# A change to a kernel

A Trainium2 kernel in raw Bass. Each change is traced through the code before it is run; then its result is given, and at the end why.

## The inputs

From the reference program:

~~~python
D_MODEL = 1024
BATCH = 1
SEQ = 512
DEPTH = 1
CHUNK = 64
Q_BLOCK = 128
N_HEADS = 8
HEAD_DIM = 64
ATTN_WIDTH = N_HEADS * 2 * HEAD_DIM
POOL_WINDOWS = (2, 4, 8, 16)
POOL_GROUP = 128
N_POOL_GROUPS = len(POOL_WINDOWS)
POOL_WIDTH = N_POOL_GROUPS * POOL_GROUP
IN_WIDTH = 3 * ATTN_WIDTH + POOL_WIDTH
N_BRANCHES = 2
N_BUCKETS = 32
MAX_DISTANCE = 128
MEM_LEN = 256
X_HEADS = 4
X_HEAD_DIM = D_MODEL // X_HEADS
N_EXPERTS = 32
TOP_K = 4
D_FF = D_MODEL
SWIGLU_ALPHA = 1.702
SWIGLU_LIMIT = 7.0
MOE_BLOCK = 128
EPS = 1e-6
kernel_name = "hybrid_diffattn_pool_moe_chunk_causal"
_drawn_inputs = setup_inputs
def setup_inputs(seed: int = 0) -> dict:
    key = jax.random.key(seed)
    ks = iter(jax.random.split(key, 40))
    L = DEPTH
    f32 = jnp.float32
    def nrm(shape, scale):
        return jax.random.normal(next(ks), shape, f32) * scale
    def gain(shape):
        return 1.0 + nrm(shape, 0.05)
    return {
        "x": nrm((BATCH, SEQ, D_MODEL), 1.0),
        "mem": nrm((BATCH, MEM_LEN, D_MODEL), 1.0),
        "norm_mix_g": gain((L, D_MODEL)),
        "w_in": nrm((L, D_MODEL, IN_WIDTH), D_MODEL ** -0.5),
        "lambda_q1": nrm((L, HEAD_DIM), 0.1),
        "lambda_k1": nrm((L, HEAD_DIM), 0.1),
        "lambda_q2": nrm((L, HEAD_DIM), 0.1),
        "lambda_k2": nrm((L, HEAD_DIM), 0.1),
        "rel_bias": nrm((N_BUCKETS, N_HEADS), 0.5),
        "subln_g": gain((L, 2 * HEAD_DIM)),
        "w_attn_up": nrm((L, ATTN_WIDTH, D_MODEL), ATTN_WIDTH ** -0.5),
        "pool_mix": nrm((L, N_POOL_GROUPS, POOL_GROUP, POOL_GROUP), POOL_GROUP ** -0.5),
        "pool_scale": 1.0 + nrm((L, POOL_WIDTH), 0.1),
        "w_pool_up": nrm((L, POOL_WIDTH, D_MODEL), POOL_WIDTH ** -0.5),
        "w_gate": nrm((L, D_MODEL, N_BRANCHES * D_MODEL), D_MODEL ** -0.5),
        "b_gate": nrm((L, N_BRANCHES * D_MODEL), 0.1),
        "w_out": nrm((L, D_MODEL, D_MODEL), D_MODEL ** -0.5),
        "norm_x_g": gain((L, D_MODEL)),
        "norm_mem_g": gain((L, D_MODEL)),
        "w_xq": nrm((L, D_MODEL, D_MODEL), D_MODEL ** -0.5),
        "w_xkv": nrm((L, D_MODEL, 2 * D_MODEL), D_MODEL ** -0.5),
        "w_xo": nrm((L, D_MODEL, D_MODEL), D_MODEL ** -0.5),
        "norm_ffn_g": gain((L, D_MODEL)),
        "w_router": nrm((L, D_MODEL, N_EXPERTS), D_MODEL ** -0.5),
        "b_router": nrm((L, N_EXPERTS), 0.01),
        "w_gu": nrm((L, N_EXPERTS, D_MODEL, 2 * D_FF), D_MODEL ** -0.5),
        "b_gu": nrm((L, N_EXPERTS, 2 * D_FF), 0.01),
        "w_down": nrm((L, N_EXPERTS, D_FF, D_MODEL), D_FF ** -0.5),
        "b_down": nrm((L, N_EXPERTS, D_MODEL), 0.01),
        "final_norm_g": gain((D_MODEL,)),
    }
def setup_inputs(seed=0):
    import zlib
    import numpy as np
    out = dict(_drawn_inputs(seed))
    spreads = {}
    factors = {'norm_x_g': 4.396, 'b_gu': 8.0, 'b_down': 8.0}
    for name, (base, spread) in spreads.items():
        noise = np.random.default_rng([zlib.crc32(name.encode()), seed]).standard_normal(out[name].shape)
        drawn = base * np.exp(spread * noise) if base else spread * noise
        out[name] = __import__('jax').numpy.asarray(drawn.astype(out[name].dtype))
    for name, factor in factors.items():
        out[name] = (out[name] * factor).astype(out[name].dtype)
    return out
~~~

## The kernel

This version passes the check below. Parts that the changes do not touch are left out, as marked.

~~~python
import math
from contextlib import ExitStack
import concourse.bass as bass
from concourse import mybir
from concourse.alu_op_type import AluOpType as ALU
F32 = mybir.dt.float32
F32R = mybir.dt.float32r
BF16 = mybir.dt.bfloat16
I32 = mybir.dt.int32
U32 = mybir.dt.uint32
ACT = mybir.ActivationFunctionType
AX = mybir.AxisListType
P = 128
D = 1024
KT = D // P
T = 512
TT = T // P
HEADS = 8
HD = 64
WINDOWS = (2, 4, 8, 16)
PAD = 16
CHUNK = 64
MEM = 256
# ... lines 24 to 26 left out
CAP = 96
EXTRA = T * TOPK // CAP
BLOCKS = E + EXTRA + 1
EPS = 1e-6
LAM_INIT = 0.8 - 0.6 * math.exp(0.0)
RELW = 640
NEG = -1e30
LIMIT = 7.0
ALPHA = 1.702
RING = 4
RAWS = 6
FIRST = 3
QTS = (0, 3, 1, 2)
# ... lines 40 to 48 stand in the diff
class Chunk:
    def __init__(self, name, c, index, first_unit, units, emptier, order):
        self.name, self.c, self.index = name, c, index
        self.first_unit, self.units = first_unit, units
        self.end_unit = first_unit + units
        self.emptier = emptier
# ... lines 55 to 61 stand in the diff
            chunks.append(Chunk(name, c, len(chunks), unit, units, emptier, emptied[emptier]))
            unit += units
            emptied[emptier] += 1
    return chunks, unit
# ... lines 66 to 71 stand in the diff
    n = abs(rel)
    large = min(8 + sum(n * n >= 64 * 2 ** j for j in range(1, 9)), 15)
    return (16 if rel > 0 else 0) + (n if n < 8 else large)
# ... lines 75 to 84 left out
def vec_column(name):
    at = 0
    for n, rows in VEC_ROWS:
        if n == name:
            return at
        at += rows
    raise KeyError(name)
def build(nc, A, out):
    with ExitStack() as ctx:
        def at(name, kb, shape, dt=F32):
            return nc.alloc_sbuf_tensor_at(name, shape, dt, offset=SB0 + int(kb * KB))
        small_at = [204 * KB]
        def small(name, shape, dt=F32):
            size = 4 if dt != BF16 else 2
            for n in shape[1:]:
                size *= n
            here = small_at[0]
            small_at[0] += (size + 31) // 32 * 32
            assert SB0 + small_at[0] <= 229344, name
            return nc.alloc_sbuf_tensor_at(name, shape, dt, offset=SB0 + here)
        def sem(name):
            return ctx.enter_context(nc.semaphore(name))
# ... lines 107 to 109 left out
        whi = at("whi", 32, [P, RING, UW], F32R)
        wlo = at("wlo", 64, [P, RING, UW], F32R)
        hThi = at("hThi", 96, [P, KT, T], F32R)
        hTlo = at("hTlo", 112, [P, KT, T], F32R)
# ... lines 114 to 121 left out
        hfT = at("hfT", 112, [P, KT, T])
        x_raw = at("x_raw", 128, [P, TT, D])
# ... lines 124 to 130 stand in the diff
        X = at("X", 160, [P, TT, D])
        kxT = at("kxT", 128, [P, KT, MEM])
# ... lines 133 to 137 left out
        relbias = at("relbias", 184, [P, 2, T])
        zexp = at("zexp", 188, [P, 2, 2, T])
        wts = at("wts", 196, [P, 2, T])
        wtsT = at("wtsT", 200, [P, 2, 4, P])
# ... lines 142 to 172 left out
        ident = small("ident", [P, P])
        ones = small("ones", [P, P], BF16)
        lower = small("lower", [P, P], BF16)
        vecT = small("vecT", [P, 53])
# ... lines 177 to 186 stand in the diff
        def later(name, shape, dt=F32):
            size = 4 if dt != BF16 else 2
# ... lines 189 to 238 left out
        relrow = at("relrow", 147, [P, E, HEADS])
        first16 = at("first16", 198.5, [P, 4, PAD])
        poolw = at("poolw", 200, [P, 4, P])
        ps = ctx.enter_context(nc.psum_tensor("ps", [P, 8, 512], F32))
# ... lines 243 to 247 left out
        hi_done, lo_done, unit_used = sem("hi_done"), sem("lo_done"), sem("unit_used")
        act_emptied, dve_emptied = sem("act_emptied"), sem("dve_emptied")
        x_in = [sem(f"x_in{t}") for t in range(TT)]
        vecs_in, lam_in, rel_in, first_in, poolw_in, mem_in, x_again, wr_in = (
            sem(n) for n in ("vecs_in", "lam_in", "rel_in", "first_in", "poolw_in", "mem_in", "x_again", "wr_in"))
        gains_in, braw_in = sem("gains_in"), sem("braw_in")
        const_step, const_ready = sem("const_step"), sem("const_ready")
        chain = sem("chain")
        vec_ps, vec_ready = sem("vec_ps"), sem("vec_ready")
        sq_done, norm_ready, turned, turn_hi, turn_lo = (
            sem(n) for n in ("sq_done", "norm_ready", "turned", "turn_hi", "turn_lo"))
        lam_dots, lam_exp = sem("lam_dots"), sem("lam_exp")
        biasrep_ready, biasrep_out = sem("biasrep_ready"), sem("biasrep_out")
        bias_in, bias_masked = sem("bias_in"), sem("bias_masked")
        pool_ready, pool_ps, mix_ready, mix_hi, mix_lo = (
            sem(n) for n in ("pool_ready", "pool_ps", "mix_ready", "mix_hi", "mix_lo"))
# ... lines 264 to 270 stand in the diff
        bias3_ready, hf_ready, hf_stored, hfT_ps, hfT_ready = (
            sem(n) for n in ("bias3_ready", "hf_ready", "hf_stored", "hfT_ps", "hfT_ready"))
        rl_ps, top_sub, top_exp, chosen_ready, rank_ps, count_ps, dest_ready, ctl_ready = (
            sem(n) for n in ("rl_ps", "top_sub", "top_exp", "chosen_ready", "rank_ps", "count_ps", "dest_ready",
                             "ctl_ready"))
        table_zeroed, table_filled, table_in = sem("table_zeroed"), sem("table_filled"), sem("table_in")
        late_const = sem("late_const")
        out_first, xo_first = sem("out_first"), sem("xo_first")
        rlT_ps, rlT_ready = sem("rlT_ps"), sem("rlT_ready")
        first_sel_ready, first_ps, first_ready = sem("first_sel_ready"), sem("first_ps"), sem("first_ready")
        zeros_ready = sem("zeros_ready")
# ... lines 282 to 286 left out
        glu_ready, gu_read, sig_ready, t_ready, hid_ready, a_turned, a_hi, a_ready = (
            sem(n) for n in ("glu_ready", "gu_read", "sig_ready", "t_ready", "hid_ready", "a_turned",
                             "a_hi", "a_ready"))
        rows_zeroed, ycur_ready, gate_ready = sem("rows_zeroed"), sem("ycur_ready"), sem("gate_ready")
        y_copied, y_added, moe_done = sem("y_copied"), sem("y_added"), sem("moe_done")
        part_in = [sem(f"part_in{t}") for t in range(TT)]
        fin_sq, fin_ready, out_stored = sem("fin_sq"), sem("fin_ready"), sem("out_stored")
# ... lines 294 to 296 left out
        W = {"q": (A["w_in"][0], 0), "k": (A["w_in"][0], D), "v": (A["w_in"][0], 2 * D), "u": (A["w_in"][0], 3 * D),
             "g0": (A["w_gate"][0], 0), "ya": (A["w_attn_up"][0], 0), "g1": (A["w_gate"][0], D),
             "yb": (A["w_pool_up"][0], 0), "xk": (A["w_xkv"][0], 0), "xv": (A["w_xkv"][0], D),
# ... lines 300 to 306 stand in the diff
            dense_loads = DENSE_UNITS // RING if m % RAWS < RING else 0
            return 16 * (dense_loads + m // RAWS + 1)
        @block.sync
        def _(sp):
# ... lines 311 to 313 left out
            def dense_unit(u):
                ch, half = UNITS[u]
                w, col = W[ch.name]
# ... lines 317 to 319 left out
                dst = raw[:, u % RING, :].rearrange("p (k n) -> p k n", k=4)
# ... lines 321 to 365 left out
        def _(pool):
# ... lines 367 to 369 left out
            pool.wait_ge(const_step, 2)
# ... lines 371 to 374 left out
            pool.dma_start(relrow[:, :, :].rearrange("p b h -> p (b h)"), A["rel_bias"].rearrange(
                "(a b) h -> a (b h)", a=1).broadcast_to([P, E * HEADS])).then_inc(rel_in, 16)
            for n, name in enumerate(("lambda_q1", "lambda_k1", "lambda_q2", "lambda_k2")):
                pool.dma_start(lamrow[:, n, :], A[name][0:1, :].broadcast_to([P, HD])).then_inc(lam_in, 16)
            pool.dma_start(first16[:, :, :].rearrange("p g t -> p (g t)"), A["first_means"].broadcast_to([P, 4 * PAD])
                           ).then_inc(first_in, 16)
# ... lines 381 to 386 stand in the diff
            pool.wait_ge(biasrep_ready, len(BUCKET_RUNS))
# ... lines 388 to 400 stand in the diff
            pool.wait_ge(mix_hi, 4)
            for t in range(MEM // P):
                pool.dma_start(mem_raw[:, t, :], A["mem"][0, t * P:(t + 1) * P, :]).then_inc(mem_in, 16)
            pool.wait_ge(unit_used, OF["xv"][-1].end_unit)
# ... lines 405 to 410 left out
            pool.dma_start(gain_ffn[:, :], A["norm_ffn_g"][0:1, :].broadcast_to([P, D])).then_inc(gains_in, 16)
# ... lines 412 to 427 left out
                   allow_small_or_imprecise_dtypes=True).then_inc(late_const, 1)
            g.iota(iota_s[:, :], [[1, CAP]], base=0, channel_multiplier=0,
# ... lines 430 to 439 stand in the diff
            def gather(block_column, copied, turned_before):
                pool.wait_ge(table_in, 16)
# ... lines 442 to 445 left out
                pool.wait_ge(idx_copied, copied)
                g.indirect_dma_start(out=xg[:, :], out_offset=None, in_=hf_rows,
# ... lines 448 to 454 stand in the diff
            def add_rows(block_column, ready, before=None):
                if before is not None:
# ... lines 457 to 463 left out
                g.indirect_dma_start(out=moe_rows, out_offset=bass.IndirectOffsetOnAxis(ap=ycur[:, 0:1], axis=0),
                                     in_=ybuf[:, :], in_offset=None, compute_op=ALU.add).then_inc(y_added, 16)
# ... lines 466 to 523 left out
        def _(act):
            s = nc.scalar
            prepared = [0]
            def prep(u):
                act.wait_ge(raw_landed[u % RING], landed(u))
                if u >= RING:
                    act.wait_ge(unit_used, u - RING + 1)
                s.activation(whi[:, u % RING, :], raw[:, u % RING, :], ACT.Copy).then_inc(hi_done, 1)
            def prep_to(end):
                while prepared[0] < min(end, DENSE_UNITS + RING):
                    prep(prepared[0])
                    prepared[0] += 1
# ... lines 536 to 545 left out
            def read_chunk(ch, tile, last=4, extra=None, held_back=0):
                act.wait_ge(unit_used, ch.end_unit)
                if extra:
                    act.wait_ge(*extra)
                for i in range(last):
                    ins = tile(i, ps[:, ch.bank + i, :])
                ins.then_inc(act_emptied, 1)
                prep_to(ch.end_unit + RING - held_back)
# ... lines 554 to 557 left out
            for t in range(TT):
# ... lines 559 to 561 left out
                s.activation(junk0[:, :], x_raw[:, t, :], ACT.Square, accum_out=stat[:, NORM_X, t:t + 1]
                             ).then_inc(sq_done, 1)
            prep_to(2)
            act.wait_ge(vec_ready, 1)
            turn_evac(0, OF["u"][0].bank, hThi, vec_column("norm_mix_g"))
# ... lines 567 to 587 stand in the diff
                    kb = QTS[st % TT] + 1
# ... lines 589 to 607 stand in the diff
            act.dma_start(moe_rows[T:, :], zeros[0:CAP, :]).then_inc(rows_zeroed, 16)
# ... lines 609 to 619 stand in the diff
            act.wait_ge(mem_in, 16 * (MEM // P))
            act.wait_ge(rows_zeroed, 16 * (TT + 2))
            squares(NORM_MEM, range(MEM // P), lambda t: mem_raw[:, t, :], junk_mem[:, :])
            def gate1_evac(ch):
                read_chunk(ch, lambda i, b: s.activation(
                    gate1[:, 4 * ch.c + i, :], b, ACT.Sigmoid,
                    bias=vecT[:, bg + 8 + 4 * ch.c + i:bg + 8 + 4 * ch.c + i + 1]))
            gate1_evac(OF["g1"][0])
            mg = vec_column("norm_mem_g")
            for k in range(KT):
                act.wait_ge(turned, KT + k // 2 * 2 + 2)
                s.activation(mThi[:, k, :], ps[:, OF["mt"][0].bank + k // 2, k % 2 * MEM:(k % 2 + 1) * MEM], ACT.Copy,
                             scale=vecT[:, mg + k:mg + k + 1]).then_inc(turn_hi, 1)
# ... lines 633 to 755 left out
        def _(dve):
# ... lines 757 to 759 left out
            def link(ins):
                links[0] += 1
                ins.then_inc(chain, 1)
                dve.wait_ge(chain, links[0])
            def prep_to(end):
                while prepared[0] < min(end, DENSE_UNITS + RING):
                    u = prepared[0]
                    dve.wait_ge(hi_done, u + 1)
                    v_.tensor_tensor(wlo[:, u % RING, :], raw[:, u % RING, :], whi[:, u % RING, :].bitcast(F32),
                                     ALU.subtract).then_inc(lo_done, 1)
                    prepared[0] += 1
            def rstd(sums, width):
                n = sums.shape[-1]
                y, t = newton[:, 0, 0:n], newton[:, 1, 0:n]
                link(v_.tensor_scalar(sums, sums, 1.0 / width, EPS, ALU.mult, ALU.add))
                link(v_.tensor_scalar(y.bitcast(I32), sums.bitcast(I32), -0.5, float(0x5F3759DF), ALU.mult, ALU.add))
                for step in range(3):
                    link(v_.scalar_tensor_tensor(out=t, in0=y, scalar=-0.5, in1=y, op0=ALU.mult, op1=ALU.mult))
                    link(v_.tensor_tensor(t, t, sums, ALU.mult))
                    link(v_.scalar_tensor_tensor(out=sums if step == 2 else y, in0=t, scalar=1.5, in1=y, op0=ALU.add,
                                                 op1=ALU.mult))
            def norm(which, tiles, dst, src):
                dve.wait_ge(sq_done, SQ_BEFORE[which] + tiles[-1] + 1)
                rstd(stat[:, which, tiles[0]:tiles[-1] + 1], D)
                for t in tiles:
                    v_.tensor_scalar(dst(t), src(t), stat[:, which, t:t + 1], None, ALU.mult).then_inc(norm_ready, 1)
            def turn_evac(turn, base, hi, lo, gcol, ks=range(KT)):
                for k in ks:
                    dve.wait_ge(turn_hi, KT * turn + k + 1)
                    v_.scalar_tensor_tensor(out=lo[:, k, :], in0=ps[:, (base + k) % 8, :], scalar=vecT[:, gcol + k:gcol + k + 1],
                                            in1=hi[:, k, :].bitcast(F32), op0=ALU.mult, op1=ALU.subtract
                                            ).then_inc(turn_lo, 1)
# ... lines 792 to 798 stand in the diff
            prep_to(2)
            turn_evac(0, OF["u"][0].bank, hThi, hTlo, vec_column("norm_mix_g"), range(KT // 2, KT))
# ... lines 801 to 815 left out
            for g, w in enumerate(WINDOWS):
# ... lines 817 to 831 left out
                link(v_.scalar_tensor_tensor(out=mixT[:, g, :], in0=padded[cur][:, PAD:], scalar=1.0 / w,
                                             in1=padded[0][:, PAD:], op0=ALU.mult, op1=ALU.subtract))
                link(v_.tensor_tensor(tmp[:, PAD:2 * PAD], padded[cur][:, PAD:2 * PAD], first16[:, g, :], ALU.mult))
# ... lines 835 to 841 stand in the diff
                v_.tensor_scalar(mixT[:, g, :], ps[:, OF["pm"][0].bank + g, :], vecT[:, pcol + g:pcol + g + 1], None,
# ... lines 843 to 894 stand in the diff
                    ins = v_.tensor_tensor(c, ps[:, ch.bank + i, :], c, ALU.mult)
                ins.then_inc(dve_emptied, 1)
                prep_to(ch.end_unit + RING)
            dve.wait_ge(dve_emptied, OF["ya"][-1].emptied)
# ... lines 899 to 1125 left out
            for t in range(0, TT, 2):
                dve.wait_ge(sq_done, 3 * TT + 2 + t + 2)
                rstd(stat[:, NORM_OUT, t:t + 2], D)
                for tt in (t, t + 1):
                    v_.scalar_tensor_tensor(out=fin[:, tt, :], in0=X[:, tt, :],
                                            scalar=stat[:, NORM_OUT, tt:tt + 1], in1=gain_out[:, :],
                                            op0=ALU.mult, op1=ALU.mult).then_inc(fin_ready, 1)
        @block.tensor
        def _(pe):
            t_ = nc.tensor
            def split_product(dst, first, second, start, stop):
                t_.matmul(dst, first[0], second[0], start=start, stop=False)
# ... lines 1138 to 1144 stand in the diff
                free_banks(ch)
                kts = 4 * ch.units
                for half in range(ch.units):
                    u = ch.first_unit + half
                    if ready:
                        pe.wait_ge(ready[0], ready[1][half])
                    pe.wait_ge(lo_done, u + 1)
                    for kk in range(4):
                        k = 4 * half + kk
                        for i in range(tiles):
                            if feature_major:
                                col = kk * 512 + i * P
                                first = (whi[:, u % RING, col:col + P], wlo[:, u % RING, col:col + P])
                                second = (act_hi[:, k, 0:n], act_lo[:, k, 0:n])
                                dst = ps[:, ch.bank + i, 0:n]
                            else:
                                first = (act_hi[:, k, i * P:(i + 1) * P], act_lo[:, k, i * P:(i + 1) * P])
                                second = (whi[:, u % RING, kk * 512:kk * 512 + 512],
                                          wlo[:, u % RING, kk * 512:kk * 512 + 512])
                                dst = ps[:, ch.bank + i, :]
                            mm = split_product(dst, first, second, k == 0, k == kts - 1)
                    mm.then_inc(unit_used, 1)
            def dense_by_tokens(chunks, act_hi, act_lo, first_done):
                for half, ch in enumerate(chunks):
                    free_banks(ch)
                    for c in range(2):
                        for j in range(2):
# ... lines 1172 to 1174 left out
                            for kk in range(4):
                                k = 4 * j + kk
                                for i in range(2):
                                    tok_ = slice((2 * half + i) * P, (2 * half + i + 1) * P)
                                    mm = split_product(
# ... lines 1180 to 1186 left out
            def turn(base, src, ready, before, done, second=None):
                for pair in range(2):
                    for k0 in (0, KT // 2):
                        if pair == 0 and k0 and second is not None:
                            pe.wait_ge(*second)
                        for t in (2 * pair, 2 * pair + 1):
                            pe.wait_ge(ready, before + t + 1)
                            for k in range(k0, k0 + KT // 2):
                                tr = t_.transpose(ps[:, (base + k) % 8, t * P:(t + 1) * P],
                                                  src[t][:, k * P:(k + 1) * P], ident[:, :])
                                if t == TT - 1:
                                    tr.then_inc(done, 1)
            pe.wait_ge(const_ready, 2)
            pe.wait_ge(vecs_in, 16 * len(VEC_ROWS))
            t_.transpose(ps[:, 6, 0:53], vecs[:, :], ident[0:53, 0:53]).then_inc(vec_ps, 1)
            pe.wait_ge(vec_ready, 1)
            turn(OF["u"][0].bank, [x_raw[:, t, :] for t in range(TT)], norm_ready, 0, turned)
# ... lines 1204 to 1265 stand in the diff
            for t in range(MEM // P):
                pe.wait_ge(norm_ready, TT + t + 1)
                for k in range(KT):
                    tr = t_.transpose(ps[:, mt.bank + k // 2, k % 2 * MEM + t * P:k % 2 * MEM + (t + 1) * P],
                                      mem_raw[:, t, k * P:(k + 1) * P], ident[:, :])
                    if t == MEM // P - 1:
                        tr.then_inc(turned, 1)
# ... lines 1273 to 1287 left out
            def cross_logits(st):
                h, qt = st // TT, st % TT
# ... lines 1290 to 1325 left out
            ROUTER, TURNED = OF["xo"][0].bank, OF["xo"][0].bank + 1
# ... lines 1327 to 1443 left out
~~~

## The check

Each version is built for the chip and then run in the instruction-level simulator with its race detector on. The run must end, and the outputs must be finite and agree with the reference within bounds. A version can fail by a data race, a semaphore race, a deadlock, NaN or inf, wrong values, a read of memory that it has not written, or a refusal by the build. The simulator fills memory that was never written with NaN and refuses most reads of bytes that still belong to an earlier tile.

## Change 1, to the kernel above

~~~diff
--- before.py
+++ after.py
@@ -40,9 +40,10 @@
 UW = 2048
 KB = 1024
 SB0 = 16512
-GROUPS = [("u", 1, 2, "dve"), ("q", 2, 2, "act"), ("k", 2, 2, "act"), ("v", 2, 2, "act"),
+GROUPS = [("u", 1, 2, "dve"), ("q", 1, 2, "act"), ("k", 1, 2, "act"), ("v", 1, 2, "act"),
           ("pm", 1, 0, "dve"),
-          ("g0", 2, 2, "act"), ("ya", 2, 2, "dve"), ("g1", 1, 2, "act"), ("mt", 1, 0, "dve"),
+          ("q", 1, 2, "fill"), ("k", 1, 2, "fill"), ("v", 1, 2, "fill"),
+          ("g0", 2, 2, "fill"), ("ya", 2, 2, "dve"), ("g1", 1, 2, "act"), ("mt", 1, 0, "dve"),
           ("g1", 1, 2, "act"), ("yb", 2, 1, "dve"),
           ("xk", 2, 2, "act"), ("xv", 2, 2, "act"), ("out", 2, 2, "dve"), ("xq", 2, 2, "act"),
           ("xo", 2, 2, "dve")]
@@ -55,7 +56,7 @@
         self.emptied = order + 1
         self.bank = 4 * (index % 2)
 def plan_chunks():
-    chunks, unit, emptied = [], 0, {"act": 0, "dve": 0}
+    chunks, unit, emptied = [], 0, {"act": 0, "dve": 0, "fill": 0}
     for name, n, units, emptier in GROUPS:
         for _ in range(n):
             c = sum(ch.name == name for ch in chunks)
@@ -66,6 +67,17 @@
 CHUNKS, DENSE_UNITS = plan_chunks()
 assert DENSE_UNITS % RING == 0
 OF = {name: [c for c in CHUNKS if c.name == name] for name, *_ in GROUPS}
+FILL = OF["q"][1:] + OF["k"][1:] + OF["v"][1:] + OF["g0"]
+TILE_MMS = 3 * KT
+CHUNK_MMS = 4 * TILE_MMS
+STEPS = HEADS * TT
+def filled(it):
+    if it >= STEPS + 2:
+        return CHUNK_MMS * len(FILL)
+    return min(17 * max(min(it + 1, 17), 0) + 9 * max(it - 16, 0), CHUNK_MMS * len(FILL))
+def unit_filled(u):
+    n = u - FILL[0].first_unit
+    return CHUNK_MMS * (n // 2) + (3 * TILE_MMS + TILE_MMS // 2 if n % 2 == 0 else CHUNK_MMS)
 VEC_ROWS = (("norm_mix_g", 8), ("norm_x_g", 8), ("norm_mem_g", 8), ("norm_ffn_g", 8), ("b_gate", 16),
             ("pool_scale", 4), ("subln_g", 1))
 def bucket(rel):
@@ -124,7 +136,7 @@
         qa = at("qa", 128, [P, HEADS, T])
         branch = at("branch", 128, [P, KT, T])
         kT = at("kT", 144, [P, HEADS, T])
-        v = at("v", 160, [P, TT, D])
+        v = at("v", 160, [P, HEADS, TT, P])
         aThi = at("aThi", 144, [P, HEADS, T], F32R)
         aTlo = at("aTlo", 160, [P, HEADS, T], F32R)
         gate1 = at("gate1", 144, [P, KT, T])
@@ -177,10 +189,13 @@
         wr = small("wr", [P, KT, E])
         stat = small("stat", [P, 5, 4])
         lam4 = small("lam4", [P, 8])
-        att = small("att", [P, 2, 8])
+        att = small("att", [P, 8, 8])
         asq = small("asq", [P, P])
         ssa = small("ssa", [P, HEADS * TT])
-        newton = small("newton", [P, 2, HEADS * TT])
+        newton = small("newton", [P, 2, 4])
+        aeps = small("aeps", [P, HEADS * TT])
+        ascale = small("ascale", [P, HEADS * TT])
+        mhalf = small("mhalf", [P, 1])
         gsub = lam4[:, 5:6]
         xst = small("xst", [P, 4, 4])
         late = [196 * KB]
@@ -264,7 +279,11 @@
         logits_ps, z_ready, neg_ready, exp_ready, w_ready, wT_ps, wT_ready, av_ps, av_read, asq_ready = (
             sem(n) for n in ("logits_ps", "z_ready", "neg_ready", "exp_ready", "w_ready", "wT_ps", "wT_ready",
                              "av_ps", "av_read", "asq_ready"))
-        a_normed, aT_ps, aT_hi, aT_lo = (sem(n) for n in ("a_normed", "aT_ps", "aT_hi", "aT_lo"))
+        asum_ready = sem("asum_ready")
+        aeps_ready, ascale_ready, aT_ps, aT_hi, aT_lo = (
+            sem(n) for n in ("aeps_ready", "ascale_ready", "aT_ps", "aT_hi", "aT_lo"))
+        tile_filled, tile_emptied, gate0_ready = sem("tile_filled"), sem("tile_emptied"), sem("gate0_ready")
+        rel_negated = sem("rel_negated")
         merged_f, merged_h, merged_l = sem("merged_f"), sem("merged_h"), sem("merged_l")
         xl_ps, xneg, xexp, xp_ready, xpT_ps, xpT_ready, xo_ps, xo_hi, xo_lo = (
             sem(n) for n in ("xl_ps", "xneg", "xexp", "xp_ready", "xpT_ps", "xpT_ready", "xo_ps", "xo_hi", "xo_lo"))
@@ -300,7 +319,6 @@
              "out": (A["w_out"][0], 0), "xq": (A["w_xq"][0], 0), "xo": (A["w_xo"][0], 0)}
         UNITS = [(ch, h) for ch in CHUNKS for h in range(ch.units)]
         MAIN, TAIL = DENSE_UNITS - 4, DENSE_UNITS
-        STEPS = HEADS * TT
         def landed(u):
             return 16 * (u // RING + 1)
         def moe_landed(m):
@@ -381,6 +399,8 @@
             pool.dma_start(poolw[:, :, :], A["pool_mix"][0].rearrange("g c d -> c g d")).then_inc(poolw_in, 16)
             pool.dma_start(wr[:, :, :], A["w_router"][0].rearrange("(k p) e -> p k e", p=P)).then_inc(wr_in, 16)
             pool.wait_ge(rel_in, 16)
+            g.tensor_scalar(relrow[:, :, :], relrow[:, :, :], -1.0, None, ALU.mult).then_inc(rel_negated, 1)
+            pool.wait_ge(rel_negated, 1)
             for b, c0, c1 in BUCKET_RUNS:
                 g.tensor_copy(biasrep[:, :, c0:c1], relrow[:, b, :].unsqueeze(2).broadcast_to([P, HEADS, c1 - c0])
                               ).then_inc(biasrep_ready, 1)
@@ -388,13 +408,35 @@
             pool.dma_start(bias_rows.rearrange("h p c -> p h c"), biasrep[:, :, :]).then_inc(biasrep_out, 16)
             pool.wait_ge(biasrep_out, 16)
             pool.wait_ge(sq_done, TT)
-            for h in range(HEADS):
-                if h >= 2:
-                    pool.wait_ge(z_ready, 2 * TT * (h - 1))
+            def load_bias(h):
                 src = bass.AP(tensor=bias_rows.tensor, offset=h * P * RELW + P - 1, ap=[[RELW - 1, P], [1, T]])
                 pool.dma_start(relbias[:, h % 2, :], src).then_inc(bias_in, 16)
+            def mask_bias(h):
                 pool.wait_ge(bias_in, 16 * (h + 1))
-                g.memset(relbias[0:CHUNK, h % 2, T - CHUNK:T], NEG).then_inc(bias_masked, 1)
+                g.memset(relbias[0:CHUNK, h % 2, T - CHUNK:T], -NEG).then_inc(bias_masked, 1)
+            g.memset(mhalf[:, :], -0.5).then_inc(const_step, 1)
+            pool.wait_ge(const_step, 3)
+            load_bias(0)
+            mask_bias(0)
+            load_bias(1)
+            mask_bias(1)
+            for st in range(STEPS):
+                pool.wait_ge(exp_ready, 2 * st + 2)
+                g.tensor_scalar(aeps[:, st:st + 1], att[:, st % 8, 4:5], att[:, st % 8, 4:5], 2 * HD * EPS, ALU.mult,
+                                ALU.mult).then_inc(aeps_ready, 1)
+                pool.wait_ge(aeps_ready, st + 1)
+                pool.wait_ge(asq_ready, st + 1)
+                g.tensor_tensor(aeps[:, st:st + 1], aeps[:, st:st + 1], ssa[:, st:st + 1], ALU.add
+                                ).then_inc(asum_ready, 1)
+                pool.wait_ge(asum_ready, st + 1)
+                g.tensor_tensor(ascale[:, st:st + 1], aeps[:, st:st + 1], mhalf[:, :], ALU.pow
+                                ).then_inc(ascale_ready, 1)
+                h = (st + 3) // TT + 1
+                if st % TT == 1 and h < HEADS:
+                    pool.wait_ge(z_ready, 2 * TT * (h - 1))
+                    load_bias(h)
+                if st % TT == 3 and h < HEADS:
+                    mask_bias(h)
             pool.wait_ge(av_ps, STEPS)
             g.memset(zeros[:, :], 0.0).then_inc(zeros_ready, 1)
             pool.wait_ge(mix_lo, 4)
@@ -430,10 +472,10 @@
                    allow_small_or_imprecise_dtypes=True).then_inc(late_const, 1)
             g.memset(pick[:, :], 1.0).then_inc(const_step, 1)
             for n in range(3):
-                pool.wait_ge(const_step, 4 + n)
+                pool.wait_ge(const_step, 5 + n)
                 g.affine_select(out=pick[E * n:E * n + E, :], in_=pick[E * n:E * n + E, :], compare_op=ALU.is_equal,
                                 fill=0.0, base=0, pattern=[[-1, E]], channel_multiplier=1).then_inc(const_step, 1)
-            pool.wait_ge(const_step, 7)
+            pool.wait_ge(const_step, 8)
             pool.wait_ge(late_const, 7)
             pool.dma_start(slot_table.rearrange("(s b) a -> s (b a)", b=BLOCKS), empty[:, :, :].rearrange("s b a -> s (b a)")
                            ).then_inc(table_zeroed, 16)
@@ -448,7 +490,7 @@
                                      in_offset=bass.IndirectOffsetOnAxis(ap=idx_cur[:, :], axis=0)
                                      ).then_inc(gathered, 16)
             def select(sel, e, ready, biased=None, used=None):
-                pool.wait_ge(const_step, 7)
+                pool.wait_ge(const_step, 8)
                 if used is not None:
                     pool.wait_ge(biased, used)
                 g.tensor_copy(sel[:, 0:CAP], pick[:, bass.ds(e, 1)].broadcast_to([3 * E, CAP])).then_inc(ready, 1)
@@ -567,21 +609,38 @@
             act.wait_ge(lam_dots, 1)
             s.activation(lam4[:, 2:4], lam4[:, 0:2], ACT.Exp).then_inc(lam_exp, 1)
             prep_to(OF["u"][0].end_unit + RING)
-            for ch in OF["q"]:
-                read_chunk(ch, lambda i, b: s.activation(qa[:, 4 * ch.c + i, :], b, ACT.Copy, scale=HD ** -0.5))
+            read_chunk(OF["q"][0], lambda i, b: s.activation(qa[:, i, :], b, ACT.Copy, scale=-HD ** -0.5))
             act.wait_ge(biasrep_out, 16)
-            for ch in OF["k"]:
-                read_chunk(ch, lambda i, b: s.activation(kT[:, 4 * ch.c + i, :], b, ACT.Copy))
-            for ch in OF["v"]:
-                read_chunk(ch, lambda i, b: s.activation(v[:, i, ch.c * 512:ch.c * 512 + 512], b, ACT.Copy),
-                           held_back=2 * ch.c)
+            read_chunk(OF["k"][0], lambda i, b: s.activation(kT[:, i, :], b, ACT.Copy))
+            read_chunk(OF["v"][0], lambda i, b: s.activation(
+                v[:, 0:4, i, :], b.rearrange("p (h d) -> p h d", h=4), ACT.Copy))
+            def read_tile(n):
+                if n % 4 == 3:
+                    act.wait_ge(unit_used, FILL[n // 4].end_unit)
+                else:
+                    act.wait_ge(tile_filled, 3 * (n // 4) + n % 4 + 1)
+                i, b = n % 4, ps[:, 6 + n % 2, :]
+                if n < 4:
+                    s.activation(qa[:, 4 + i, :], b, ACT.Copy, scale=-HD ** -0.5).then_inc(tile_emptied, 1)
+                elif n < 8:
+                    s.activation(kT[:, 4 + i, :], b, ACT.Copy).then_inc(tile_emptied, 1)
+                elif n < 12:
+                    s.activation(v[:, 4:8, i, :], b.rearrange("p (h d) -> p h d", h=4), ACT.Copy
+                                 ).then_inc(tile_emptied, 1)
+                else:
+                    act.wait_ge(aT_ps, n - 12 + 1)
+                    s.activation(branch[:, n - 12, :], b, ACT.Copy).then_inc(tile_emptied, 1)
+            def turn_head(h):
+                act.wait_ge(aT_ps, h + 1)
+                s.activation(aThi[:, h, :], ps[:, 5, :], ACT.Copy, scale=gsub).then_inc(aT_hi, 1)
+            read = 0
             for it in range(STEPS + 4):
                 if it < STEPS:
                     n = P * (QTS[it % TT] + 1)
-                    act.wait_ge(neg_ready, it + 1)
+                    act.wait_ge(z_ready, 2 * it + 2)
                     for m in range(2):
-                        s.activation(zexp[:, it % 2, m, 0:n], zexp[:, it % 2, m, 0:n], ACT.Exp,
-                                     bias=att[:, it % 2, 2 + m:3 + m], accum_out=att[:, it % 2, 4 + m:5 + m]
+                        s.activation(zexp[:, it % 2, m, 0:n], zexp[:, it % 2, m, 0:n], ACT.Exp, scale=-1.0,
+                                     bias=att[:, it % 8, m:m + 1], accum_out=att[:, it % 8, 4 + m:5 + m]
                                      ).then_inc(exp_ready, 1)
                 st = it - 1
                 if 0 <= st < STEPS:
@@ -589,19 +648,29 @@
                     act.wait_ge(wT_ps, st + 1)
                     if st >= 2:
                         act.wait_ge(av_ps, st - 1)
-                    s.activation(wtsT[:, st % 2, 0:kb, :], ps[:, 4 + st % 2, 0:kb * P].rearrange(
+                    s.activation(wtsT[:, st % 2, 0:kb, :], ps[:, 2, 0:kb * P].rearrange(
                         "p (k q) -> p k q", k=kb), ACT.Copy).then_inc(wT_ready, 1)
-                st = it - 4
+                st = it - 3
                 if 0 <= st < STEPS:
-                    h, qt = st // TT, QTS[st % TT]
-                    act.wait_ge(av_read, st + 1)
+                    act.wait_ge(av_ps, st + 1)
                     if st > 0:
                         act.wait_ge(asq_ready, st)
-                    s.activation(asq[:, :], qa[:, h, qt * P:(qt + 1) * P], ACT.Square,
-                                 accum_out=ssa[:, TT * h + qt:TT * h + qt + 1]).then_inc(asq_ready, 1)
-            for h in range(HEADS):
-                act.wait_ge(aT_ps, h + 1)
-                s.activation(aThi[:, h, :], ps[:, (OF["g0"][0].bank + h) % 8, :], ACT.Copy, scale=gsub).then_inc(aT_hi, 1)
+                    s.activation(asq[:, :], ps[:, 3 + st % 2, 0:P], ACT.Square, accum_out=ssa[:, st:st + 1]
+                                 ).then_inc(asq_ready, 1)
+                if it % TT == 0 and it >= 2 * TT:
+                    turn_head(it // TT - 2)
+                while read < 4 * len(FILL) and filled(it - 1) >= TILE_MMS * (read + 1):
+                    read_tile(read)
+                    read += 1
+                while prepared[0] < FILL[-1].end_unit + RING and filled(it - 2) >= unit_filled(prepared[0] - RING):
+                    prep(prepared[0])
+                    prepared[0] += 1
+            turn_head(HEADS - 1)
+            bg = vec_column("b_gate")
+            for k in range(KT):
+                act.wait_ge(tile_emptied, 12 + k + 1)
+                s.activation(branch[:, k, :], branch[:, k, :], ACT.Sigmoid, bias=vecT[:, bg + k:bg + k + 1]
+                             ).then_inc(gate0_ready, 1)
             act.wait_ge(zeros_ready, 1)
             for t in range(TT):
                 act.dma_start(moe_rows[t * P:(t + 1) * P, :], zeros[:, :]).then_inc(rows_zeroed, 16)
@@ -609,11 +678,6 @@
             act.dma_start(hf_rows[T:, :], zeros[0:CAP, :]).then_inc(rows_zeroed, 16)
             for i in range(4):
                 s.activation(mixhi[:, i, :], mixT[:, i, :], ACT.Copy).then_inc(mix_hi, 1)
-            prep_to(OF["v"][-1].end_unit + RING)
-            bg = vec_column("b_gate")
-            for ch in OF["g0"]:
-                read_chunk(ch, lambda i, b: s.activation(
-                    branch[:, 4 * ch.c + i, :], b, ACT.Sigmoid, bias=vecT[:, bg + 4 * ch.c + i:bg + 4 * ch.c + i + 1]))
             for ch in OF["ya"]:
                 act.wait_ge(dve_emptied, ch.emptied)
                 prep_to(ch.end_unit + RING)
@@ -792,7 +856,8 @@
             dve.wait_ge(vec_ps, 1)
             link(v_.tensor_copy(vecT[:, :], ps[:, 6, 0:53]))
             sub = vec_column("subln_g")
-            v_.tensor_scalar(gsub, vecT[:, sub:sub + 1], 1.0 - LAM_INIT, None, ALU.mult).then_inc(vec_ready, 1)
+            v_.tensor_scalar(gsub, vecT[:, sub:sub + 1], (1.0 - LAM_INIT) * math.sqrt(2 * HD), None, ALU.mult
+                             ).then_inc(vec_ready, 1)
             norm(NORM_X, range(TT), lambda t: x_raw[:, t, :], lambda t: x_raw[:, t, :])
             prep_to(1)
             turn_evac(0, OF["u"][0].bank, hThi, hTlo, vec_column("norm_mix_g"), range(KT // 2))
@@ -835,7 +900,7 @@
                 v_.tensor_tensor(mixT[:, g, 0:PAD], tmp[:, PAD:2 * PAD], padded[0][:, PAD:2 * PAD],
                                  ALU.subtract).then_inc(pool_ready, 1)
                 dve.wait_ge(pool_ready, g + 1)
-            prep_to(OF["v"][-1].end_unit + RING - 2)
+            prep_to(OF["v"][0].end_unit + RING - 2)
             pcol = vec_column("pool_scale")
             for g in range(4):
                 dve.wait_ge(pool_ps, g + 1)
@@ -843,52 +908,52 @@
                                  ALU.mult).then_inc(mix_ready, 1)
             dve.wait_ge(mix_ready, 4)
             v_.memset(newton[:, 0, 0:1], 0.0).then_inc(dve_emptied, 1)
-            for it in range(STEPS + 3):
+            prep_to(OF["v"][0].end_unit + RING)
+            def turn_head(h):
+                dve.wait_ge(aT_hi, h + 1)
+                v_.scalar_tensor_tensor(out=aTlo[:, h, :], in0=ps[:, 5, :], scalar=gsub,
+                                        in1=aThi[:, h, :].bitcast(F32), op0=ALU.mult, op1=ALU.subtract
+                                        ).then_inc(aT_lo, 1)
+            for it in range(STEPS + 4):
                 if it < STEPS:
-                    h, qt, b = it // TT, QTS[it % TT], it % 2
-                    n = P * (qt + 1)
+                    h, b, n = it // TT, it % 2, P * (QTS[it % TT] + 1)
+                    if it >= 2:
+                        dve.wait_ge(w_ready, it - 1)
                     dve.wait_ge(logits_ps, it + 1)
                     dve.wait_ge(bias_masked, h + 1)
                     for m in range(2):
-                        v_.tensor_tensor_reduce(zexp[:, b, m, 0:n], ps[:, 2 * b + m, 0:n], relbias[:, h % 2, T - n:T],
-                                                1.0, -3e38, ALU.add, ALU.max, att[:, b, m:m + 1]).then_inc(z_ready, 1)
-                    dve.wait_ge(z_ready, 2 * it + 2)
-                    v_.tensor_scalar(att[:, b, 2:4], att[:, b, 0:2], -1.0, None, ALU.mult).then_inc(neg_ready, 1)
+                        v_.tensor_tensor_reduce(zexp[:, b, m, 0:n], ps[:, m, 0:n], relbias[:, h % 2, T - n:T],
+                                                1.0, 3e38, ALU.add, ALU.min, att[:, it % 8, m:m + 1]
+                                                ).then_inc(z_ready, 1)
+                st = it - 4
+                if 0 <= st < STEPS:
+                    h, qt = st // TT, QTS[st % TT]
+                    dve.wait_ge(ascale_ready, st + 1)
+                    v_.tensor_scalar(qa[:, h, qt * P:(qt + 1) * P], ps[:, 3 + st % 2, 0:P], ascale[:, st:st + 1], None,
+                                     ALU.mult).then_inc(av_read, 1)
                 st = it - 1
                 if 0 <= st < STEPS:
-                    b, n = st % 2, P * (QTS[st % TT] + 1)
+                    b, n, a = st % 2, P * (QTS[st % TT] + 1), st % 8
                     dve.wait_ge(exp_ready, 2 * st + 2)
-                    link(v_.reciprocal(att[:, b, 6:8], att[:, b, 4:6]))
-                    link(v_.tensor_scalar(zexp[:, b, 1, 0:n], zexp[:, b, 1, 0:n], att[:, b, 7:8], lam4[:, 4:5],
+                    link(v_.reciprocal(att[:, a, 6:7], att[:, a, 5:6]))
+                    link(v_.tensor_scalar(att[:, a, 7:8], att[:, a, 6:7], att[:, a, 4:5], lam4[:, 4:5],
                                           ALU.mult, ALU.mult))
                     if st >= 2:
                         dve.wait_ge(wT_ps, st - 1)
-                    v_.scalar_tensor_tensor(out=wts[:, b, 0:n], in0=zexp[:, b, 0, 0:n], scalar=att[:, b, 6:7],
-                                            in1=zexp[:, b, 1, 0:n], op0=ALU.mult, op1=ALU.add).then_inc(w_ready, 1)
-                    dve.wait_ge(w_ready, st + 1)
-                st = it - 3
-                if 0 <= st < STEPS:
-                    h, qt = st // TT, QTS[st % TT]
-                    dve.wait_ge(av_ps, st + 1)
-                    v_.tensor_copy(qa[:, h, qt * P:(qt + 1) * P], ps[:, 6 + st % 2, 0:P]).then_inc(av_read, 1)
-            dve.wait_ge(asq_ready, STEPS)
-            rstd(ssa[:, :], 2 * HD)
-            for h in range(HEADS):
-                o = qa[:, h, :].rearrange("p (q d) -> p q d", q=TT)
-                v_.tensor_tensor(o, o, ssa[:, h * TT:(h + 1) * TT].unsqueeze(2).broadcast_to([P, TT, P]),
-                                 ALU.mult).then_inc(a_normed, 1)
-            for h in range(HEADS):
-                dve.wait_ge(aT_hi, h + 1)
-                v_.scalar_tensor_tensor(out=aTlo[:, h, :], in0=ps[:, (OF["g0"][0].bank + h) % 8, :], scalar=gsub,
-                                        in1=aThi[:, h, :].bitcast(F32), op0=ALU.mult, op1=ALU.subtract
-                                        ).then_inc(aT_lo, 1)
+                    v_.scalar_tensor_tensor(out=wts[:, b, 0:n], in0=zexp[:, b, 1, 0:n], scalar=att[:, a, 7:8],
+                                            in1=zexp[:, b, 0, 0:n], op0=ALU.mult, op1=ALU.add).then_inc(w_ready, 1)
+                if it % TT == 1 and it > 2 * TT:
+                    turn_head(it // TT - 2)
+                while prepared[0] < FILL[-1].end_unit + RING and filled(it - 3) >= unit_filled(prepared[0] - RING):
+                    prep_to(prepared[0] + 1)
+            turn_head(HEADS - 1)
             for i in range(4):
                 dve.wait_ge(mix_hi, i + 1)
                 v_.tensor_tensor(mixlo[:, i, :], mixT[:, i, :], mixhi[:, i, :].bitcast(F32),
                                  ALU.subtract).then_inc(mix_lo, 1)
-            prep_to(OF["g0"][-1].end_unit + RING)
+            prep_to(FILL[-1].end_unit + RING)
             for ch in OF["ya"]:
-                dve.wait_ge(act_emptied, OF["g0"][ch.c].emptied)
+                dve.wait_ge(gate0_ready, 4 * ch.c + 4)
                 dve.wait_ge(unit_used, ch.end_unit)
                 for i in range(4):
                     c = branch[:, 4 * ch.c + i, :]
@@ -1138,7 +1203,10 @@
                 t_.matmul(dst, first[0], second[1], start=False, stop=False)
                 return t_.matmul(dst, first[1], second[0], start=False, stop=stop)
             def free_banks(ch):
-                if ch.index >= 2:
+                if ch.name == "ya":
+                    pe.wait_ge(av_read, STEPS)
+                    pe.wait_ge(tile_emptied, 4 * len(FILL))
+                elif ch.index >= 2:
                     old = CHUNKS[ch.index - 2]
                     pe.wait_ge(act_emptied if old.emptier == "act" else dve_emptied, old.emptied)
             def dense(ch, act_hi, act_lo, feature_major, ready=None, n=T, tiles=4):
@@ -1204,62 +1272,108 @@
             halves = (KT // 2, KT)
             dense(OF["u"][0], hThi, hTlo, True, (turn_lo, halves))
             dense(OF["q"][0], hThi, hTlo, True)
-            dense(OF["q"][1], hThi, hTlo, True)
-            for ch in OF["k"]:
-                dense(ch, hThi, hTlo, True)
-            for ch in OF["v"]:
-                dense(ch, hThi, hTlo, False)
+            dense(OF["k"][0], hThi, hTlo, True)
+            dense(OF["v"][0], hThi, hTlo, False)
             pe.wait_ge(poolw_in, 16)
             pe.wait_ge(pool_ready, 4)
             free_banks(OF["pm"][0])
             for g in range(4):
                 t_.matmul(ps[:, OF["pm"][0].bank + g, :], poolw[:, g, :], mixT[:, g, :], start=True, stop=True
                           ).then_inc(pool_ps, 1)
-            pe.wait_ge(act_emptied, OF["v"][-1].emptied)
+            pe.wait_ge(act_emptied, OF["v"][0].emptied)
+            pe.wait_ge(dve_emptied, OF["pm"][0].emptied)
+            def fill():
+                for c, ch in enumerate(FILL):
+                    for i in range(4):
+                        n = 4 * c + i
+                        if n >= 2:
+                            pe.wait_ge(tile_emptied, n - 1)
+                        for half in range(2):
+                            u = ch.first_unit + half
+                            if i == 0:
+                                pe.wait_ge(lo_done, u + 1)
+                            for kk in range(4):
+                                k = 4 * half + kk
+                                if ch.name != "v":
+                                    col = kk * 512 + i * P
+                                    first = (whi[:, u % RING, col:col + P], wlo[:, u % RING, col:col + P])
+                                    second = (hThi[:, k, :], hTlo[:, k, :])
+                                else:
+                                    first = (hThi[:, k, i * P:(i + 1) * P], hTlo[:, k, i * P:(i + 1) * P])
+                                    second = (whi[:, u % RING, kk * 512:kk * 512 + 512],
+                                              wlo[:, u % RING, kk * 512:kk * 512 + 512])
+                                dst = ps[:, 6 + n % 2, :]
+                                t_.matmul(dst, first[0], second[0], start=k == 0, stop=False)
+                                yield
+                                t_.matmul(dst, first[0], second[1], start=False, stop=False)
+                                yield
+                                mm = t_.matmul(dst, first[1], second[0], start=False, stop=k == KT - 1)
+                                if kk == 3 and i == 3:
+                                    mm.then_inc(unit_used, 1)
+                                elif k == KT - 1:
+                                    mm.then_inc(tile_filled, 1)
+                                yield
+            filler = fill()
+            issued = [0]
+            def fill_to(count):
+                while issued[0] < count:
+                    next(filler)
+                    issued[0] += 1
             def logits(st):
                 h, qt = st // TT, QTS[st % TT]
                 n = P * (qt + 1)
-                if st >= 2:
-                    pe.wait_ge(z_ready, 2 * (st - 1))
+                if st >= 1:
+                    pe.wait_ge(z_ready, 2 * st)
+                if st == HEADS // 2 * TT:
+                    pe.wait_ge(tile_emptied, 8)
                 for m in range(2):
-                    mm = t_.matmul(ps[:, 2 * (st % 2) + m, 0:n], qa[m * HD:(m + 1) * HD, h, qt * P:(qt + 1) * P],
+                    mm = t_.matmul(ps[:, m, 0:n], qa[m * HD:(m + 1) * HD, h, qt * P:(qt + 1) * P],
                                    kT[m * HD:(m + 1) * HD, h, 0:n], start=True, stop=True)
                 mm.then_inc(logits_ps, 1)
             logits(0)
+            def turn_head(h):
+                pe.wait_ge(av_read, TT * (h + 1))
+                if h >= 1:
+                    pe.wait_ge(aT_lo, h)
+                for q in range(TT):
+                    tr = t_.transpose(ps[:, 5, q * P:(q + 1) * P], qa[:, h, q * P:(q + 1) * P], ident[:, :])
+                tr.then_inc(aT_ps, 1)
             for it in range(STEPS + 2):
+                third = (filled(it) - filled(it - 1)) // 3
+                if it % TT == 0 and it >= 2 * TT:
+                    turn_head(it // TT - 2)
                 if it + 1 < STEPS:
                     logits(it + 1)
+                fill_to(filled(it - 1) + third)
                 st = it - 1
                 if 0 <= st < STEPS:
                     pe.wait_ge(w_ready, st + 1)
-                    if st >= 2:
-                        pe.wait_ge(wT_ready, st - 1)
+                    if st >= 1:
+                        pe.wait_ge(wT_ready, st)
                     for kb in range(QTS[st % TT] + 1):
-                        tr = t_.transpose(ps[:, 4 + st % 2, kb * P:(kb + 1) * P], wts[:, st % 2, kb * P:(kb + 1) * P],
+                        tr = t_.transpose(ps[:, 2, kb * P:(kb + 1) * P], wts[:, st % 2, kb * P:(kb + 1) * P],
                                           ident[:, :])
                     tr.then_inc(wT_ps, 1)
+                fill_to(filled(it - 1) + 2 * third)
                 st = it - 2
                 if 0 <= st < STEPS:
                     h = st // TT
                     pe.wait_ge(wT_ready, st + 1)
                     if st >= 2:
                         pe.wait_ge(av_read, st - 1)
+                    if st == HEADS // 2 * TT:
+                        pe.wait_ge(tile_emptied, 12)
                     qt = QTS[st % TT]
                     for kb in range(qt + 1):
-                        mm = t_.matmul(ps[:, 6 + st % 2, 0:P], wtsT[:, st % 2, kb, :], v[:, kb, h * P:(h + 1) * P],
+                        mm = t_.matmul(ps[:, 3 + st % 2, 0:P], wtsT[:, st % 2, kb, :], v[:, h, kb, :],
                                        start=kb == 0, stop=kb == qt)
                     mm.then_inc(av_ps, 1)
-            pe.wait_ge(av_read, STEPS)
-            for h in range(HEADS):
-                pe.wait_ge(a_normed, h + 1)
-                for q in range(TT):
-                    tr = t_.transpose(ps[:, (OF["g0"][0].bank + h) % 8, q * P:(q + 1) * P], qa[:, h, q * P:(q + 1) * P], ident[:, :])
-                tr.then_inc(aT_ps, 1)
-            for ch in OF["g0"]:
-                pe.wait_ge(aT_lo, 4 * (ch.c + 1))
-                dense(ch, hThi, hTlo, True)
+                if it < STEPS:
+                    fill_to(filled(it))
+            fill_to(filled(STEPS + 2))
+            turn_head(HEADS - 1)
             for ch in OF["ya"]:
-                dense(ch, aThi, aTlo, True)
+                dense(ch, aThi, aTlo, True, (aT_lo, (4, 8)))
             dense(OF["g1"][0], hThi, hTlo, True)
             mt = OF["mt"][0]
             free_banks(mt)
~~~

### Trace

1. Hunks in the order of the diff.
- GROUPS and `plan_chunks`: q, k and v split into a first chunk and a "fill" chunk; g0 becomes "fill".
- `FILL`, `filled`, `unit_filled`: a schedule of matmul counts per loop trip.
- `v` becomes `[P, HEADS, TT, P]`; `att` gets 8 slots; `newton` shrinks; `aeps`, `ascale`, `mhalf` are new.
- Semaphores: `asum_ready`, `aeps_ready`, `ascale_ready`, `tile_filled`, `tile_emptied`, `gate0_ready`, `rel_negated`. `STEPS` moves up.
- Pool: bias negated, `mhalf` set, per-step scale computed, bias loads inside the step loop; `const_step` counts rise by one.
- ACT: q, k, v evacuation, `read_tile`, `turn_head`, new exp and Square, weight prep inside the loop; the g0 `read_chunk` calls and a `prep_to` go.
- DVE: `gsub` factor, prep bounds, min-reduction, `turn_head`, prep inside the loop, `gate0_ready` for ya.
- PE: `free_banks` for ya, `fill()`, attention on banks 0 to 5, fill tiles on banks 6 and 7.

2. Chunk numbers. Units: u 0-1, q0 2-3, k0 4-5, v0 6-7, pm none, q1 8-9, k1 10-11, v1 12-13, g0 14-17, ya 18-21. `FILL[0].first_unit` is 8 and `FILL[-1].end_unit` is 18. ya has indices 10 and 11, so banks 0-3 and 4-7. The "fill" emptier would be looked up only for ya, whose branch in `free_banks` waits on `av_read` 32 and `tile_emptied` 20 instead. pm sits in banks 0-3 and waits for k0 to be emptied. This closes.

3. Is the new mathematics the same? Logits and bias are negated, the minimum is minus the maximum, and `scale=-1.0` with that bias gives exp(l - max). The mask is +1e30, which gives 0. The weights are e0 + e1·(s0/s1)·`lam4[4]`, so the output is s0 times the former one. The scale is (sum + 128·EPS·s0²)^-0.5 with √128 in `gsub`. These agree.

4. Does early turning overwrite live data? `aThi[:, h]` covers `kT[:, h]`, `aTlo[:, h]` covers `v[:, h]` (2 KiB each in the new layout), and `branch[:, h]` covers `qa[:, h]`. PE turns head h after `av_read` reaches 4(h+1), and `read_tile(12+h)` waits `aT_ps` h+1. Every former reader is finished. Closed by `pe.wait_ge(av_read, TT * (h + 1))` and `act.wait_ge(aT_ps, n - 12 + 1)`.

5. PSUM banks. Logits use 0 and 1 after `z_ready` 2·st. The turned weights use 2 after `wT_ready` st. AV uses 3 and 4 after `av_read` st-1. ACT's Square and DVE's copy read the same AV bank, but DVE waits on `ascale_ready`, which follows `asq_ready`; two engines on one bank and quadrant would collide by the Trainium skill's "PSUM — Partial Sum Buffer", and here they are ordered. Bank 5 is turned again after `aT_lo` h. Fill tile n waits `tile_emptied` n-1.

6. Pool. `mhalf` raises `const_step` and the wait is 3. The old pick waits 4+n imply three earlier increments; two precede the visible wait of 2, and the lines that hold the third are left out, but counts 5 and 8 fit one addition. For bias loads, st=1 gives h=2 and waits `z_ready` 8; st=3 masks h=2; st=5 gives h=3 and waits 16. Those z steps need no later scale. At DVE trip 8, `bias_masked` 3 comes from Pool st=3, which needs ACT trip 6. No cycle. Whether `pow` on Pool's `tensor_tensor` is accepted, the Trainium skill does not say.

7. Fill counts. `TILE_MMS` is 24, `CHUNK_MMS` 96, total 480. `filled(0)`=17, `filled(16)`=289, `filled(31)`=424, `filled(33)`=289+9·17=442, `filled(34)`=480. PE's `logits(16)` at trip 15 needs `tile_emptied` 8; ACT reads tile 7 at trip 12 (17·12=204 ≥ 192). AV step 16 at PE trip 18 needs 12; ACT reads tile 11 at trip 17 (289 ≥ 288). Tiles 18 and 19 are read at ACT trip 35; tile 19 needs `aT_ps` 8, which PE's final `turn_head(7)` supplies after `aT_lo` 7, given at DVE trip 33. No cycle inside the loop.

8. Does the weight prep keep up? Units 8-11 are prepared by v0's `read_chunk` (8+4=12). In the ACT loop, unit 12 needs `filled(it-2)` ≥ `unit_filled(8)`=84, met at trip 6. Unit 14 needs 180. Unit 18 needs `unit_filled(14)`=288+84=372: `filled(26)`=379, so trip 28. Unit 19 needs 384: `filled(27)`=388, so trip 29. DVE follows one trip later, and PE needs each of these units only afterwards.

9. Are units 20 and 21 prepared? Unit 20 needs `unit_filled(16)`: n = 8, so 96·4+84 = 468. The ACT loop is `range(STEPS + 4)`, whose last trip is 35, and it tests `filled(33)` = 442. The jump to 480 starts only at argument 34, which ACT would use on trip 36. So ACT leaves the loop with `prepared[0]` = 20 and `hi_done` = 20.

10. Who prepares them afterwards? ACT runs `turn_head(HEADS - 1)`, eight Sigmoids, the zero DMAs and the four `mixhi` copies. The old `prep_to(OF["v"][-1].end_unit + RING)` and g0's `read_chunk`, whose own prep reached 22, are removed. Next is `for ch in OF["ya"]: act.wait_ge(dve_emptied, ch.emptied)` and only then `prep_to(ch.end_unit + RING)`. ya[0].emptied is 3 (u is 1, pm is 2).

11. What raises `dve_emptied` to 3? DVE's ya loop, after ya[0]'s four multiplies. Before that loop DVE runs `prep_to(FILL[-1].end_unit + RING)`, that is `prep_to(22)`. Its own loop stopped at 20 too, since `filled(32)`=433. For u=20 it does `dve.wait_ge(hi_done, 21)`. Only ACT's `prep` gives that increment at this point, and ACT is behind `dve_emptied` 3.
So ACT waits for DVE's ya[0], and DVE waits for ACT's unit 20. The hunks and the printed line cover ACT from the loop to this wait, so no unseen line intervenes.

12. Can PE break it? PE can compute ya[0], since units 18 and 19 have `lo_done` 20, but it raises neither `hi_done` nor `dve_emptied`. It then stops at ya[1] on `lo_done` 21. SP loading raw weights also does not help.

13. Weighing. Aliasing, banks, bias and signs close. The deadlock of steps 9 to 11 holds on every schedule, as it follows from constants, and it precedes any output. The pow operand and the left-out DVE pool lines stay small doubts. The forecast is a hang at ya[0], with ACT on `dve_emptied` and DVE on `hi_done`.

Verdict before the run: it deadlocks (chance of passing: 3 in 100).

### Result

The version deadlocked.

~~~text
DeadlockException: Deadlock detected!
simulate(): machine quiescent with 42 timeline(s) still parked — deadlock:
  core 0 I-1665: parked on SemWait { wait: SyncWait { sync_type: semaphore, id: 110, ant_name: Some("dve_emptied"), wait_mode: sem_ge_imm, wait_value: Some(3), wait_reg: None }, receive_overhead_ns: 4 }
  core 0 I-231: parked on SemWait { wait: SyncWait { sync_type: semaphore, id: 107, ant_name: Some("lo_done"), wait_mode: sem_ge_imm, wait_value: Some(21), wait_reg: None }, receive_overhead_ns: 0 }
  core 0 I-2915: parked on SemWait { wait: SyncWait { sync_type: semaphore, id: 106, ant_name: Some("hi_done"), wait_mode: sem_ge_imm, wait_value: Some(21), wait_reg: None }, receive_overhead_ns: 7 }
  core 0 I-5223: parked on SemWait { wait: SyncWait { sync_type: semaphore, id: 107, ant_name: Some("lo_done"), wait_mode: sem_ge_imm, wait_value: Some(21), wait_reg: None }, receive_overhead_ns: 29 }
[cut]
~~~

## Trying a fix

Steps 9 to 11 hold: I-1665 is ACT on `dve_emptied` 3, and I-2915 is DVE on `hi_done` 21, for unit 20. I-5223, on `lo_done` 21, fits PE at ya[1]. ACT must prepare units 20 and 21 before the ya wait, where the removed `prep_to` stood.

~~~diff
--- before.py
+++ after.py
@@ -679,4 +679,5 @@
             for i in range(4):
                 s.activation(mixhi[:, i, :], mixT[:, i, :], ACT.Copy).then_inc(mix_hi, 1)
+            prep_to(FILL[-1].end_unit + RING)
             for ch in OF["ya"]:
                 act.wait_ge(dve_emptied, ch.emptied)
~~~

The call prepares units 20 and 21 and takes `hi_done` to 22. Its waits are `unit_used` 17 and 18, which PE's fill raises without ya, and ACT has already seen 18 in `read_tile(19)`. DVE then reaches `lo_done` 22 and finishes ya[0], giving `dve_emptied` 3. No memory or count is added. The risk left is a fault in what the hang kept from running, such as an aliased buffer in left-out lines or a wrong value. Chance of passing: 85 in 100.

The patched version passed the check.

The run confirms that the fault is gone and that the check finds none behind it; the patched version was not run on a chip. The patch cures the fault: it restores the missing preparation instead of altering a wait. It gives up none of the change's overlap, since units 12 to 19 are still prepared inside the loop. The try names only two of the call's waits: `prep` also waits on `raw_landed` for units 20 and 21. The loads that raise it stand in left-out lines, and the passing run shows that they arrive.

## Why change 1 failed

The rule comes from the code: a wait never ends if an increment that it needs to reach its count stands behind another wait that itself depends on it. Before the change, ACT's g0 `read_chunk` calls prepared up to unit 21 ahead of the ya wait, whatever the loop did. A chip would hang too (not run); the Trainium skill's "Debugging Trainium Hangs" lists unsatisfiable semaphore waits as a cause.

The trace in hindsight. Steps 9 to 11 decided it and hold. Step 8 is false in one detail: k0's `read_chunk` already reaches `prep_to(10)` (6 + 4), so it prepares units 8 and 9, and v0's `read_chunk` adds only 10 and 11. Nothing in the forecast rests on this.

The patched version keeps everything else, so the doubt of step 6 about `pow` on Pool is settled for the build and the simulator. The left-out third `const_step` increment, on which step 6 also rested, is very likely there, since the waits for 5 and 8 were met. Step 12's stop of PE on `lo_done` 21 fits the message, though the engine is not named.

To carry over. When work in a loop is paced by a count schedule, evaluate the schedule at the last trip of each engine's loop, and check that every item left over is issued before the first wait that depends on it, above all where a catch-up call was removed.
